# A change to a kernel

A Trainium2 kernel in Tile. Each change is traced through the code before it is run; then its result is given, and at the end why.

## The inputs

From the reference program:

~~~python
D_MODEL = 1024
BATCH = 1
SEQ = 512
DEPTH = 1
GRID_W = 64
CTX_LEN = 256
D_MIX = D_MODEL
GLA_WIDTH = D_MIX // 2
POOL_WIDTH = D_MIX - GLA_WIDTH
GLA_HEADS = 4
GLA_DV = GLA_WIDTH // GLA_HEADS
GLA_DK = GLA_DV // 2
GLA_QK = GLA_HEADS * GLA_DK
GATE_RANK = 16
GATE_NORMALIZER = 16.0
GLA_CHUNK = 64
POOL_GROUPS = 4
POOL_GC = POOL_WIDTH // POOL_GROUPS
POOL_WINDOWS = (2, 4, 8, 16)
N_EXPERTS = 32
TOP_K = 4
D_FF = D_MODEL
SWIGLU_LIMIT = 7.0
SWIGLU_ALPHA = 1.702
EXPERT_BLOCK = 128
N_MOD = 6
EPS = 1e-6
D_IN = 2 * GLA_QK + 2 * GLA_WIDTH + 2 * GATE_RANK + POOL_WIDTH
SPLIT_POINTS = (GLA_QK, 2 * GLA_QK, 2 * GLA_QK + GLA_WIDTH, 2 * GLA_QK + 2 * GLA_WIDTH,
                2 * GLA_QK + 2 * GLA_WIDTH + GATE_RANK, 2 * GLA_QK + 2 * GLA_WIDTH + 2 * GATE_RANK)
DEPTH_2 = 2
MIX_WIDTH = 2 * D_MODEL
FOURIER_WIDTH = MIX_WIDTH // 2
N_FOURIER_GROUPS = 4
FOURIER_GROUP = FOURIER_WIDTH // N_FOURIER_GROUPS
ATTN_WIDTH = MIX_WIDTH - FOURIER_WIDTH
HEAD_DIM = 128
def setup_inputs(seed=0):
    out = dict(first_inputs(seed))
    for name, value in second_inputs(seed + 1).items():
        if name != "x":
            out[name + "_2"] = value
    return out
def setup_inputs(seed=0):
    import zlib
    import numpy as np
    out = dict(_drawn_inputs(seed))
    spreads = {}
    factors = {'norm_mix_w': 4.42,
     'norm_mlp_w': 2.998,
     'gla_norm_w': 7.949,
     'b_router': 4.036,
     'b_gu': 8.0,
     'b_down': 8.0,
     'even_norm_2': 6.114,
     'q_gain_2': 8.0,
     'k_gain_2': 8.0,
     'odd_norm_2': 13.984,
     'gate_a_b_2': 64.0,
     'gate_x_b_2': 62.292,
     'final_norm_2': 7.999,
     'conv_b_2': 6.208}
    for name, (base, spread) in spreads.items():
        noise = np.random.default_rng([zlib.crc32(name.encode()), seed]).standard_normal(out[name].shape)
        drawn = base * np.exp(spread * noise) if base else spread * noise
        out[name] = __import__('jax').numpy.asarray(drawn.astype(out[name].dtype))
    for name, factor in factors.items():
        out[name] = (out[name] * factor).astype(out[name].dtype)
    return out
~~~

## The kernel

This version passes the check below. Parts that the changes do not touch are left out, as marked.

~~~python
from contextlib import ExitStack
import numpy as np
import concourse.bass as bass
import concourse.tile as tile
from concourse import mybir
from concourse._compat import with_exitstack
F32 = mybir.dt.float32
F32R = mybir.dt.float32r
BF = mybir.dt.bfloat16
I32 = mybir.dt.int32
U8 = mybir.dt.uint8
AF = mybir.ActivationFunctionType
OP = mybir.AluOpType
# ... lines 14 to 16 left out
D = 1024
T = 512
NT = 4
KT = 8
EPS = 1e-6
WINDOWS = (2, 4, 8, 16)
NE = 32
# ... lines 24 to 26 left out
SLOTS = 96
# ... lines 28 to 34 left out
def constants():
# ... lines 36 to 68 left out
    for n, w in enumerate(WINDOWS):
        lo = w // 2
        hi = w - 1 - lo
# ... lines 72 to 90 left out
def bcast(ap, n, off=0, parts=128):
    return bass.AP(tensor=ap.tensor, offset=ap.offset + off, ap=[[0, parts], [1, n]])
class Ctx:
    pass
def setup(ctx, tc, I, C, S):
    nc = S.nc = tc.nc
    S.tc, S.I, S.C = tc, I, C
    S.const = ctx.enter_context(tc.tile_pool(name="const", bufs=1, reuse_waits="tile"))
    S.dram = ctx.enter_context(tc.tile_pool(name="scratch", bufs=1, space=DRAM))
    k = S.const.tile([128, K_COLS], F32, name="cst_k")
    nc.sync.dma_start(k, C["cst_k"])
    S.k = k
    S.ident = k[:, K_ID:K_ID + 128]
    S.h2d = S.dram.tile([T, D], F32, name="h2d")
    S.ydr = S.dram.tile([T + SLOTS, D], F32, name="ydr")
    S.mhalf = S.const.tile([128, 8], F32, name="mhalf")
    nc.gpsimd.memset(S.mhalf, -0.5)
    S.vt1 = S.const.tile([128, 128], F32, name="vt1")
# ... lines 109 to 114 left out
    S.act_prev = r.ins
    return r
def split(S, hi, lo, src):
    if S.any:
        S.nc.any.tensor_copy(hi, src)
    else:
        S.nc.scalar.copy(hi, src)
    S.nc.vector.tensor_tensor(lo, src, hi.bitcast(F32), op=OP.subtract)
def mm3(S, ps, lh, ll, rh, rl, start, stop):
    mm = S.nc.tensor.matmul
    mm(ps, lh, rh, start=start, stop=False)
    mm(ps, lh, rl, start=False, stop=False)
    mm(ps, ll, rh, start=False, stop=stop)
class Weights:
    def __init__(self, S, ctx, words, raw, name, order=None):
        self.S, self.words, self.raw = S, words, raw
# ... lines 131 to 135 left out
    def open_parts(self, ctx, parts, name, order=None):
        self.parts, self.m, self.more = parts, 0, None
# ... lines 138 to 141 left out
    def pair(self):
        m = self.m % (self.parts + (self.more is not None))
        self.m += 1
        if m == self.parts:
            return [self.more.tile([128, self.words], F32R, name=n, tag="more" + n) for n in ("whi", "wlo")]
# ... lines 147 to 149 left out
        S = self.S
# ... lines 151 to 164 left out
    def get(self, view, shape):
        S = self.S
        rv = self.early.pop(0) if self.early else self.load(view, shape)
        n = int(np.prod(shape[1:]))
        hi, lo = self.pair()
# ... lines 170 to 181 left out
def phase_a(S):
    nc, tc, I, C = S.nc, S.tc, S.I, S.C
    x, cx = I["x"][0], I["ctx"][0]
    w_ada, w_in = I["w_ada"][0], I["w_in"][0]
    mm = nc.tensor.matmul
    pool = lambda c, name: c.enter_context(tc.tile_pool(name=name, bufs=1, reuse_waits="tile"))
    psum = lambda c, name: c.enter_context(tc.tile_pool(name=name, bufs=1, space=PSUM, reuse_waits="tile"))
    with ExitStack() as ax:
        W = Weights(S, ax, 1024, 4, "a_w")
# ... lines 191 to 200 left out
        adr = S.adr = S.dram.tile([4, D], F32, name="adr")
# ... lines 202 to 230 left out
        def token_major(n, c0, kn, p, tiles, src, ahead=False):
# ... lines 232 to 244 left out
            for k0 in range(0, KT, kn):
                wh, wl = nxt
# ... lines 247 to 280 left out
            bank = lambda name: ps.tile([128, 512], F32, name=name, tag="bank", bufs=8)
# ... lines 282 to 412 left out
        bank = lambda name: ps.tile([128, 512], F32, name=name, tag="g", bufs=4)
# ... lines 414 to 421 left out
        def pools():
            pp.extend(fbank(f"pp{m}") for m in range(4))
            for k0 in (0, 2, 4, 6):
                wh, wl = W.get(cols(1568, 512, k0, 2), [128, 2, 512])
# ... lines 426 to 477 left out
        def decays(i):
            tk = slice(i * 128, (i + 1) * 128)
# ... lines 480 to 508 left out
        def scores(i, E):
            for d in range(2):
                p = bank("pA")
                rows = slice(d * 64, (d + 1) * 64)
                for h in range(4):
                    mm(p[:, h * 128:(h + 1) * 128], E[rows, 1, h, :], E[rows, 0, h, :], start=True, stop=True)
                nc.vector.copy_predicated(Z[:, d], msk[:, d, None, :].to_broadcast([128, 4, 128]),
# ... lines 516 to 522 left out
        for m in range(4):
            act(S, gs[:, m], gs[:, m], AF.Silu)
            nc.vector.tensor_tensor(gs[:, m], gs[:, m], gnw[:, None, :].to_broadcast([128, 4, 128]), op=OP.mult)
        with ExitStack() as a1:
# ... lines 527 to 531 left out
            split(S, wp[:, 0], wp[:, 1], r)
            St = big.tile([128, 8, 4, 128], F32, name="St", tag="xTl")
            prev = None
            for s in range(11):
# ... lines 536 to 539 left out
                for h in range(4):
                    for d, (ti, half) in ((0, cf), (1, cb)):
                        r = slice(half * 64, half * 64 + 64)
                        mm(p[d * 64:(d + 1) * 64, h * 128:(h + 1) * 128], kdec[r, ti, h, d, :],
                           v[r, ti, h * 128:(h + 1) * 128], start=True, stop=True)
                cur = late.tile([128, 4, 128], F32, name="stt", tag="stt", bufs=2)
                if prev is None:
# ... lines 547 to 552 left out
                if s >= 3:
                    nc.scalar.copy(St[0:64, s - 3], cur[0:64])
                    nc.scalar.copy(St[64:128, 10 - s], cur[64:128])
# ... lines 556 to 561 left out
        attend_out(S, ax, fin, big, late, mt, W, bank, fbank, adr, acol, wp, A, v, Q2, St, gs, mTp)
def windows(S, pl, g, pp, mTp):
    nc, C = S.nc, S.C
    def ranges(steps, n):
        need = [(8, 8 + n)]
        for a, b in reversed(steps[1:]):
            lo, hi = need[0]
            need.insert(0, (lo - a, hi + b))
# ... lines 570 to 576 left out
    nc.scalar.copy(P0[:, :, 8:72], pp.rearrange("p (r c) -> p r c", r=8))
    V = pl.tile([128, 16, 64], F32, name="V0", tag="V", bufs=2)
    if g < 3:
        eng.memset(V[:, 0:4, :], 0.0)
        eng.memset(V[:, 12:16, :], 0.0)
    cur = P0
    for l, ((a, b), (lo, hi)) in enumerate(zip(steps, ranges(steps, 64))):
        if l == lv - 1:
            eng.tensor_tensor(V[:, 4:12, :], cur[:, :, lo - a:hi - a], cur[:, :, lo + b:hi + b], op=OP.add)
        else:
            n = pl.tile([128, 8, 80], F32, name="Ph", tag="Ph", bufs=2)
            eng.tensor_tensor(n[:, :, lo:hi], cur[:, :, lo - a:hi - a], cur[:, :, lo + b:hi + b], op=OP.add)
            cur = n
    if g < 3:
        for (a, b), (lo, hi) in zip(steps, ranges(steps, 8)):
            n = pl.tile([128, 16, 64], F32, name="Pv", tag="V", bufs=2)
            lo, hi = lo - 4, hi - 4
            eng.tensor_tensor(n[:, lo:hi, :], V[:, lo - a:hi - a, :], V[:, lo + b:hi + b, :], op=OP.add)
            V = n
        tot = V[:, 4:12, :]
    else:
        for n in (4, 2, 1):
            eng.tensor_tensor(V[:, 4:4 + n, :], V[:, 4:4 + n, :], V[:, 4 + n:4 + 2 * n, :], op=OP.add)
        tot = V[:, 4:5, :].to_broadcast([128, 8, 64])
    m = pl.tile([128, 8, 64], F32, name="mean", tag="mean", bufs=1)
    nc.scalar.dma_start(m.rearrange("p r c -> p (r c)"), bcast(C["cst_rc"], T, off=g * T))
    eng.tensor_tensor(m, tot, m, op=OP.mult)
    eng.tensor_tensor(m, m, P0[:, :, 8:72], op=OP.subtract)
    split(S, mTp[:, 0, g, :], mTp[:, 1, g, :], m.rearrange("p r c -> p (r c)"))
def pool_out(S, wp, bank, g, mTp):
# ... lines 607 to 611 left out
    nc.vector.scalar_tensor_tensor(mTp[:, 1, g, :], p, sc, mTp[:, 0, g, :].bitcast(F32), op0=OP.mult, op1=OP.subtract)
def attend_out(S, ax, fin, big, late, mt, W, bank, fbank, adr, acol, wp, A, v, Q2, St, gs, mTp):
    nc, tc, I = S.nc, S.tc, S.I
    mm = nc.tensor.matmul
# ... lines 616 to 620 left out
    nc.gpsimd.dma_start(g1b, bcast(adr, D, off=0))
    br = fin.tile([128, NE], F32, name="br")
    last = nc.gpsimd.dma_start(br, bcast(I["b_router"], NE))
    with tc.issue_after(last.ins):
        nc.gpsimd.dma_start(S.ydr[T:, :], x[0:SLOTS])
# ... lines 626 to 630 left out
    V = S.V
    for c, val in ((1, None), (2, 1.0)):
        for i in range(NT):
            nc.gpsimd.memset(V[:, i, :, c], 128.0 * i if val is None else val)
    nc.gpsimd.tensor_copy(V[:, :, :, 0], S.k[:, K_P:K_P + 1, None].to_broadcast([128, NT, NE]))
# ... lines 636 to 641 left out
    swr = big.tile([128, 2 * D + KT * NE], F32, name="sw", tag="qk")
    sw = swr[:, 0:2 * D].rearrange("p (a d) -> p a d", a=2)
    wr = swr[:, 2 * D:].rearrange("p (k e) -> p k e", k=KT)
    mTg = mt.tile([128, 2, 4, T], F32R, name="mTg", tag="xTh")
    on = {}
    def attended(i):
        p = bank("po")
        for h in range(4):
            e = slice(h * 128, (h + 1) * 128)
            mm(p[:, e], A[:, i, h, :], v[:, i, e], start=True, stop=False, skip_group_check=True)
            for c in range(2):
                cc = 2 * i + c
                tk = slice(cc * 64, cc * 64 + 64)
                mm(p[c * 64:c * 64 + 64, e], Q2[:, h, tk], St[:, cc, h, :], start=False, stop=True,
# ... lines 656 to 665 left out
    def turned(i):
        p2 = bank("pot")
        for h in range(4):
            nc.tensor.transpose(p2[:, h * 128:(h + 1) * 128], on[i][:, h, :], S.ident)
        tk = slice(i * 128, (i + 1) * 128)
        split(S, mTg[:, 0, :, tk], mTg[:, 1, :, tk], p2.rearrange("p (h t) -> p h t", h=4))
# ... lines 672 to 674 left out
    for h in range(2):
        cells = [fbank("pw") for _ in range(NT)]
        for k0 in (0, 2):
            wh, wl = nxt
# ... lines 679 to 684 left out
            for k in range(2):
                kk = k0 + k
                for i in range(NT):
                    tk = slice(i * 128, (i + 1) * 128)
                    mm3(S, cells[i], mTp[:, 0, kk, tk], mTp[:, 1, kk, tk], wh[:, k, :], wl[:, k, :], kk == 0, kk == 3)
# ... lines 690 to 694 left out
        for i in range(NT):
            add(i, slice(h * 512, (h + 1) * 512), cells[i])
# ... lines 697 to 699 left out
    for h in range(2):
        for k0 in (0, 2):
            r = W.load(wout(k0, h), [128, 2, 512])
            split(S, wo[h][0][:, k0:k0 + 2, :], wo[h][1][:, k0:k0 + 2, :], r)
    nc.gpsimd.dma_start(wr, I["w_router"][0].rearrange("(k p) e -> p k e", p=128))
    p = bank("pbr")
    for k in range(KT):
        mm(p[:, :NE], acol[:, 8 + k:9 + k].to_broadcast([128, 128]), wr[:, k, :], start=k == 0, stop=k == KT - 1)
    nc.vector.tensor_tensor(br, p[:, :NE], br, op=OP.add)
    nc.vector.tensor_tensor(wr, wr, acol[:, 16:24, None].to_broadcast([128, KT, NE]), op=OP.mult)
    plg, hT, ss, h2 = {}, {}, {}, {}
    def projected(i, h):
        tk = slice(i * 128, (i + 1) * 128)
        p = fbank("pw2")
        for k in range(4):
            mm3(S, p, mTg[:, 0, k, tk], mTg[:, 1, k, tk], wo[h][0][:, k, :], wo[h][1][:, k, :], k == 0, k == 3)
        c = slice(h * 512, (h + 1) * 512)
# ... lines 717 to 727 left out
    def scored(i, h):
        if h == 0:
            hT[i] = late.tile([128, KT, 128], F32, name="hT", tag=("Z", "Q2")[i % 2])
            plg[i] = bank("plg")
        p = bank("pht")
        for k in range(4):
            nc.tensor.transpose(p[:, k * 128:(k + 1) * 128], x1[:, i, (h * 4 + k) * 128:(h * 4 + k + 1) * 128], S.ident)
        nc.scalar.copy(hT[i][:, h * 4:h * 4 + 4, :], p.rearrange("p (k t) -> p k t", k=4))
        for k in range(h * 4, h * 4 + 4):
            mm(plg[i][:, :NE], hT[i][:, k, :], wr[:, k, :], start=k == 0, stop=k == KT - 1)
    def routed(i):
        tk = slice(i * 128, (i + 1) * 128)
# ... lines 740 to 743 left out
        nc.vector.scalar_tensor_tensor(lg, plg[i][:, :NE], rs, br, op0=OP.mult, op1=OP.add)
        nc.vector.scalar_tensor_tensor(h2[i], h2[i], rs, sw[:, 0], op0=OP.mult, op1=OP.add)
        S.h2d_last = nc.gpsimd.dma_start(S.h2d[tk, :], h2[i]).ins
        nc.gpsimd.dma_start(S.ydr[tk, :], x1[:, i, :])
        if S.dbg:
            nc.sync.dma_start(S.dbg["logits"][tk, :], lg)
            nc.sync.dma_start(S.dbg["h2"][tk, :], h2[i])
# ... lines 751 to 759 left out
    def weighted(i, lg, m8, nm, e4):
        nc.vector.tensor_scalar(nm[:, 0:1], m8[:, 0:1], -1.0, None, op0=OP.mult)
        act(S, e4, m8[:, 0:4], AF.Exp, bias=nm[:, 0:1], accum_out=nm[:, 1:2])
        wd = fin.tile([128, NE], F32, name="wd", tag="wd", bufs=1)
        act(S, wd, lg, AF.Exp, bias=nm[:, 0:1])
        nc.vector.reciprocal(nm[:, 2:3], nm[:, 1:2])
        nc.vector.scalar_tensor_tensor(wd, wd, nm[:, 2:3], maskb[:, i, :], op0=OP.mult, op1=OP.mult)
        for c in range(3):
            nc.vector.tensor_copy(V[:, i, :, 3 + c], wd)
            if c < 2:
                nc.vector.tensor_tensor(wd, wd, V[:, i, :, 3 + c], op=OP.subtract)
    def placed(i):
        p = bank("ppos")
        for j in range(i + 1):
            mm(p[:, :NE], ltb if j == i else onesb, maskb[:, j, :], start=j == 0, stop=j == i)
# ... lines 775 to 777 left out
    for n, dst in ((1, sw[:, 0]), (2, sw[:, 1])):
        nc.gpsimd.dma_start(dst, bcast(adr, D, off=n * D))
    nmw = late.tile([128, D], F32, name="nmw", tag="E")
    nc.scalar.dma_start(nmw, bcast(I["norm_mlp_w"], D))
# ... lines 782 to 797 left out
    for i in range(NT):
        mm(p[:SLOTS, 0:2], oh0[:, i], V[:, i, 0, 0:2], start=i == 0, stop=i == NT - 1)
    t = late.tile([SLOTS, 2], F32, name="tk0", tag="ss4", bufs=2)
    nc.vector.tensor_copy(t, p[:SLOTS, 0:2])
    S.first = nc.vector.tensor_tensor(S.gi0, t[:, 0:1], t[:, 1:2], op=OP.add).ins
    weighted(NT - 1, *last)
    p = bank("pcnt")
    for j in range(NT):
        mm(p[:, :NE], onesb, maskb[:, j, :], start=j == 0, stop=j == NT - 1)
    nc.vector.tensor_copy(S.cnt, p[:, :NE])
def tables(S, pl, bank, b):
    nc = S.nc
    es = slice(b * 4, b * 4 + 4)
    oh = pl.tile([128, NT, 4, SLOTS], BF, name="oh", tag="oh", bufs=1)
    iota = S.k[:, None, K_IOTA:K_IOTA + SLOTS].to_broadcast([128, 4, SLOTS])
    for i in range(NT):
        nc.vector.tensor_tensor(oh[:, i], iota, S.pos[:, i, es, None].to_broadcast([128, 4, SLOTS]), op=OP.is_equal)
    p = bank("ptab")
    for e in range(4):
        for i in range(NT):
            nc.tensor.matmul(p[:SLOTS, e * 6:e * 6 + 6], oh[:, i, e, :], S.V[:, i, b * 4 + e, :], start=i == 0, stop=i == NT - 1)
    sl = pl.tile([SLOTS, 4, 6], F32, name="sl", tag="sl", bufs=2)
    nc.vector.tensor_copy(sl, p[:SLOTS, 0:24].rearrange("p (e c) -> p e c", e=4))
    t = pl.tile([SLOTS, 4, 4], F32, name="tsl", tag="tsl", bufs=2)
    tok, sct = t[:, :, 0], t[:, :, 1]
    nc.vector.tensor_tensor(tok, sl[:, :, 0], sl[:, :, 1], op=OP.add)
    nc.vector.tensor_copy(S.gi[:, es], tok)
    nc.vector.scalar_tensor_tensor(sct, sl[:, :, 2], S.k[:SLOTS, K_NSLOT:K_NSLOT + 1], tok, op0=OP.mult, op1=OP.add)
    nc.vector.tensor_scalar(S.si[:, es], sct, S.k[:SLOTS, K_SLOT:K_SLOT + 1], None, op0=OP.add)
    nc.vector.tensor_tensor(sct, sl[:, :, 3], sl[:, :, 4], op=OP.add)
    nc.vector.tensor_tensor(S.wt[:, es], sct, sl[:, :, 5], op=OP.add)
# ... lines 829 to 842 left out
    S.over = n, x, j1
def overflow(S, pl, ps, bank, W):
    nc, tc, I = S.nc, S.tc, S.I
    mm = nc.tensor.matmul
    n, x, j1 = S.over
    ow = [t.bitcast(F32) for t in W.pair()]
    with tc.If(n > 0), tc.For_i(0, n):
# ... lines 850 to 862 left out
        nc.sync.dma_start(pe[:, :, None], S.pos[:, :, bass.ds(e, 1)])
        nc.sync.dma_start(ve[:, :, None, :], S.V[:, :, bass.ds(e, 1), :])
        nc.vector.tensor_tensor(be, j1, r[:, 1:2], op=OP.subtract)
        nc.vector.tensor_scalar(be, be, float(SLOTS), None, op0=OP.mult)
        nc.vector.tensor_scalar(pe, pe, be, None, op0=OP.subtract)
        oh = pl.tile([128, NT, 4, SLOTS], BF, name="oh", tag="oh", bufs=1)
        iota = S.k[:, None, K_IOTA:K_IOTA + SLOTS].to_broadcast([128, NT, SLOTS])
        nc.vector.tensor_tensor(oh[:, 0], iota, pe[:, :, None].to_broadcast([128, NT, SLOTS]), op=OP.is_equal)
        p = bank("optab")
        for i in range(NT):
            mm(p[:SLOTS, 0:6], oh[:, 0, i, :], ve[:, i, :], start=i == 0, stop=i == NT - 1)
        sl = pl.tile([SLOTS, 10], F32, name="osl")
        oi = pl.tile([SLOTS, 2], I32, name="ooi")
        nc.vector.tensor_copy(sl[:, 0:6], p[:SLOTS, 0:6])
        nc.vector.tensor_tensor(sl[:, 6:7], sl[:, 0:1], sl[:, 1:2], op=OP.add)
        nc.vector.tensor_copy(oi[:, 0:1], sl[:, 6:7])
        nc.vector.scalar_tensor_tensor(sl[:, 7:8], sl[:, 2:3], S.k[:SLOTS, K_NSLOT:K_NSLOT + 1], sl[:, 6:7],
                                       op0=OP.mult, op1=OP.add)
        nc.vector.tensor_scalar(oi[:, 1:2], sl[:, 7:8], S.k[:SLOTS, K_SLOT:K_SLOT + 1], None, op0=OP.add)
        nc.vector.tensor_tensor(sl[:, 8:9], sl[:, 3:4], sl[:, 4:5], op=OP.add)
        nc.vector.tensor_tensor(sl[:, 9:10], sl[:, 8:9], sl[:, 5:6], op=OP.add)
        xo = pl.tile([SLOTS, D], F32, name="xg", tag="xg", bufs=2)
        nc.gpsimd.indirect_dma_start(out=xo, out_offset=None, in_=S.h2d,
                                     in_offset=bass.IndirectOffsetOnAxis(ap=oi[:, 0:1], axis=0))
        def turned(src, tag):
            t = pl.tile([128, KT, SLOTS], F32, name="o" + tag, tag=tag, bufs=2)
            for h in range(2):
                p = bank("ot")
                for k in range(4):
                    kk = h * 4 + k
                    nc.tensor.transpose(p[:, k * SLOTS:(k + 1) * SLOTS], src[:, kk * 128:(kk + 1) * 128], S.ident[:SLOTS, :SLOTS])
                nc.scalar.copy(t[:, h * 4:h * 4 + 4, :], p[:, :4 * SLOTS].rearrange("p (k t) -> p k t", k=4))
            return t
        def weights(view, n, k):
            w = ow[k % 2][:, :n]
            nc.sync.dma_start(w, view.rearrange("o p c -> (o p) c"))
            return w
        def bias(view, n):
            b = pl.tile([SLOTS, D], F32, name="ob", tag="y", bufs=2)
            nc.sync.dma_start(b, view.to_broadcast([SLOTS, D]))
            return b
        xt = turned(xo, "xTh")
        p = ps.tile([SLOTS, 2048], F32, name="opgu", tag="gu", bufs=1)
        for k in range(KT):
            w = weights(I["w_gu"][0, bass.ds(e, 1), k * 128:(k + 1) * 128, :], 2048, k)
            for c in range(4):
                mm(p[:, c * 512:(c + 1) * 512], xt[:, k, :], w[:, c * 512:(c + 1) * 512], start=k == 0, stop=k == KT - 1)
        g = pl.tile([SLOTS, D], F32, name="g", tag="g", bufs=1)
        u = pl.tile([SLOTS, D], F32, name="u", tag="u", bufs=1)
        nc.vector.tensor_tensor(g, p[:, 0:D], bias(I["b_gu"][0, bass.ds(e, 1), 0:D], 0), op=OP.add)
        nc.vector.tensor_tensor(u, p[:, D:2 * D], bias(I["b_gu"][0, bass.ds(e, 1), D:2 * D], 1), op=OP.add)
        nc.vector.tensor_scalar(g, g, 7.0, None, op0=OP.min)
        nc.scalar.activation(g, g, AF.Silu, scale=ALPHA)
        nc.vector.tensor_scalar(u, u, 7.0, -7.0, op0=OP.min, op1=OP.max)
        nc.vector.scalar_tensor_tensor(u, u, 1.0, g, op0=OP.add, op1=OP.mult)
        nc.vector.tensor_scalar(u, u, 1.0 / ALPHA, None, op0=OP.mult)
        at = turned(u, "xTl")
        p = ps.tile([SLOTS, D], F32, name="opd", tag="dn", bufs=1)
        for k in range(KT):
# ... lines 922 to 929 stand in the diff
    nc, tc, I = S.nc, S.tc, S.I
# ... lines 931 to 938 stand in the diff
        ps = bx.enter_context(tc.tile_pool(name="b_ps", bufs=1, space=PSUM, reuse_waits="tile"))
        def bank(name):
            return ps.tile([128, 512], F32, name=name, tag="tr", bufs=2)
# ... lines 942 to 948 stand in the diff
            gi = S.gi[:, e:e + 1] if gi is None else gi
            S.gathered = nc.gpsimd.indirect_dma_start(out=xg[e], out_offset=None, in_=S.h2d,
                                         in_offset=bass.IndirectOffsetOnAxis(ap=gi, axis=0)).ins
        def turn(src, dst, e, name, bufs, scale=1.0):
            dst[e] = [pl.tile([128, KT, SLOTS], F32R, name=name + n, tag=name + n, bufs=bufs) for n in "hl"]
            for h in range(2):
                p = bank("p" + name)
                for k in range(4):
                    kk = h * 4 + k
                    nc.tensor.transpose(p[:, k * SLOTS:(k + 1) * SLOTS], src[:, kk * 128:(kk + 1) * 128], S.ident[:SLOTS, :SLOTS])
                hi, lo = [t[:, h * 4:h * 4 + 4, :] for t in dst[e]]
                p = p[:, :4 * SLOTS].rearrange("p (k t) -> p k t", k=4)
                if scale == 1.0:
                    split(S, hi, lo, p)
# ... lines 963 to 971 stand in the diff
                for h in (32, 96):
                    nc.vector.tensor_tensor(bt[h:h + 32], br[h:h + 32], bt[h:h + 32].bitcast(F32), op=OP.subtract)
        def gate_up(e, between):
            p = ps.tile([SLOTS, 2048], F32, name="pgu", tag="gu", bufs=1)
            xh, xl = xT.pop(e)
            for k in range(KT):
                if k in between:
                    between[k]()
                wh, wl = held.pop(0) if held else W.get(I["w_gu"][0, e, k * 128:(k + 1) * 128, :], [128, 2048])
                for a, w in ((xh, wh), (xh, wl), (xl, wh)):
                    for c in range(4):
# ... lines 983 to 989 stand in the diff
            u = pl.tile([SLOTS, D], F32, name="u", tag="u", bufs=1)
            nc.vector.tensor_scalar(g, p[:, 0:D], 7.0, None, op0=OP.min)
            nc.scalar.activation(g, g, AF.Silu, scale=ALPHA)
            nc.vector.tensor_scalar(u, p[:, D:2 * D], 7.0, -7.0, op0=OP.min, op1=OP.max)
            nc.vector.scalar_tensor_tensor(u, u, 1.0, g, op0=OP.add, op1=OP.mult)
# ... lines 995 to 1002 stand in the diff
                               [128, 2, D])
                for k in range(2):
# ... lines 1005 to 1013 stand in the diff
        ahead = [I["w_gu"][0, e, k * 128:(k + 1) * 128, :] for e in range(2) for k in range(KT)]
# ... lines 1015 to 1031 stand in the diff
        held = [W.get(I["w_gu"][0, 0, k * 128:(k + 1) * 128, :], [128, 2048]) for k in range(HN)]
# ... lines 1033 to 1043 stand in the diff
                ac[e] = swiglu(e, p)
                if e == 6:
                    vectors(S, pl, bank)
                if e + 2 < NE:
                    gather(e + 2)
            if e > 0:
                down(e - 1)
            if e < NE:
                turn(ac.pop(e), aT, e, "aT", 1, 1.0 / ALPHA)
def turned(S, pl, bank, xT, i, xn):
    nc = S.nc
    tk = slice(i * 128, (i + 1) * 128)
    for h in range(2):
        p = bank("pxn")
        for k in range(4):
            c = slice((h * 4 + k) * 128, (h * 4 + k + 1) * 128)
            nc.tensor.transpose(p[:, k * 128:(k + 1) * 128], xn[:, c], S.ident)
        split(S, xT[0][:, h * 4:h * 4 + 4, tk], xT[1][:, h * 4:h * 4 + 4, tk], p.rearrange("p (k t) -> p k t", k=4))
def project_tm(S, W, bank, w, xT, c0, n=512):
    p = [bank("pjt") for _ in range(NT)]
    kn = 1024 // n
    for k0 in range(0, KT, kn):
        wh, wl = W.get(w[k0 * 128:(k0 + kn) * 128, c0:c0 + n].rearrange("(k p) c -> p k c", p=128), [128, kn, n])
        for k in range(kn):
            kk = k0 + k
            for m in range(NT):
                c = slice(m * 128, (m + 1) * 128)
                mm3(S, p[m][:, :n], xT[0][:, kk, c], xT[1][:, kk, c], wh[:, k, :], wl[:, k, :], kk == 0, kk == KT - 1)
    return p
def project_fm(S, W, bank, w, xT, c0, nt=1, between=lambda: None):
    p = [bank("pjf") for _ in range(2)]
    ks = []
    for k0 in range(0, KT, 4):
        ks.append(W.get(w[k0 * 128:(k0 + 4) * 128, c0:c0 + 256].rearrange("(k p) c -> p k c", p=128), [128, 4, 256]))
    for t in range(nt):
        tk = slice(t * T // nt, (t + 1) * T // nt)
        if t == 1:
            between()
        for kk in range(KT):
            wh, wl = ks[kk // 4]
            for m in range(2):
                c = slice(m * 128, (m + 1) * 128)
                mm3(S, p[m][:, tk], wh[:, kk % 4, c], wl[:, kk % 4, c], xT[0][:, kk, tk], xT[1][:, kk, tk],
                    kk == 0, kk == KT - 1)
    return p
def mixed(S, pl, bufs, src):
    sh = pl.tile([128, T], F32R, name="sh", tag="sh", bufs=bufs)
    sl = pl.tile([128, T], F32R, name="sl", tag="sl", bufs=bufs)
    split(S, sh, sl, src)
    return sh, sl
class OutProj:
    def __init__(self, S, W, banks, w, src, cells, first, last):
        self.S, self.W, self.w, self.src = S, W, w, src
        self.p = banks and dict(zip(cells, banks))
        self.cells, self.first, self.last = cells, first, last
    def go(self, k, wh, wl, sh, sl, c):
        i, h = c
        tk, cs = slice(i * 128, (i + 1) * 128), slice(h * 512, (h + 1) * 512)
        mm3(self.S, self.p[c], sh[:, tk], sl[:, tk], wh[:, cs], wl[:, cs], k == self.first, k == self.last)
    def parts(self, pl, k, tags, bufs):
        sh, sl = [pl.tile([128, T], F32R, name="s" + n, tag=t, bufs=bufs) for n, t in zip("hl", tags)]
        split(self.S, sh, sl, self.src[:, k, :])
        return sh, sl
    def run(self, pl, ks, tags=("sh", "sl"), bufs=3):
        for k in ks:
            wh, wl = self.W.get(self.w[k * 128:(k + 1) * 128, :], [128, D])
            sh, sl = self.parts(pl, k, tags, bufs)
            for c in self.cells:
                self.go(k, wh, wl, sh, sl, c)
    def by_cell(self, pl, ks, done=lambda c: None):
        held = []
        for k in ks:
            r = self.W.load(self.w[k * 128:(k + 1) * 128, :], [128, D])
            wh, wl = [pl.tile([128, D], F32R, name="wk" + n, tag="wk" + n, bufs=len(ks)) for n in "hl"]
            split(self.S, wh, wl, r)
            held.append((k, wh, wl, *self.parts(pl, k, ("kh", "kl"), len(ks))))
# ... lines 1120 to 1124 left out
    nc, I = S.nc, S.I
# ... lines 1126 to 1133 left out
def vectors(S, pl, bank):
# ... lines 1135 to 1139 left out
    for src, dst, n in ((r2, S.v2, 112), (r3, S.v3, 80)):
        p = bank("pvt")
        nc.tensor.transpose(p[:, :n], src, S.ident[:n, :n])
# ... lines 1143 to 1161 left out
    nc.vector.tensor_scalar(S.spp, s, 8.0, None, op0=OP.mult)
def spectra_loads(S, W, fpl):
    nc, I, C = S.nc, S.I, S.C
# ... lines 1165 to 1172 left out
def spectra(S, W, ws, bank, tmp, fw):
    nc = S.nc
    dc = W.get(None, [128, 2, 512])
    S.gd = S.dram.tile([4, 256, 512], F32, name="gd")
    out = []
    for g in range(4):
        if g % 2 == 0:
            wc = [ws[:, g * 2 + n:g * 2 + n + 2] for n in (0, 2)]
            split(S, *wc, fw[g // 2])
            wc = [t.rearrange("p g (k c) -> p g k c", k=2) for t in wc]
        o = tmp[:, g * 2:g * 2 + 2, :]
        for m in range(2):
            p = bank("pG")
            for cs in range(2):
                for k in range(2):
                    c = slice(cs * 256 + m * 128, cs * 256 + (m + 1) * 128)
                    mm3(S, p[:, cs * 256:(cs + 1) * 256], dc[0][:, k, c], dc[1][:, k, c], wc[0][:, g % 2, k, :],
                        wc[1][:, g % 2, k, :], k == 0, k == 1)
            nc.scalar.copy(o[:, m, :], p)
        out.append(o)
    return out
def fourier(S, W, bank, bank2, fin, ds, mix, gates):
    nc, tc, I, C = S.nc, S.tc, S.I, S.C
    with ExitStack() as fx:
        pl = fx.enter_context(tc.tile_pool(name="f_pool", bufs=1, reuse_waits="tile"))
        for m in range(8 - 2 * len(gates)):
            act(S, mix[:, m, :], mix[:, m, :], AF.Silu)
        def channels(g):
            fi = [pl.tile([128, 2, T], F32R, name="fi" + n, tag="fi" + n, bufs=2) for n in "hl"]
            split(S, fi[0], fi[1], fin[:, g * 2:g * 2 + 2, :])
            Gh, Gl = W.get(S.gd[g].rearrange("(k p) c -> p k c", p=128), [128, 2, 512])
            Y = [pl.tile([128, 2, 2, 256], F32R, name="Y" + n, tag="Y" + n, bufs=2) for n in "hl"]
            for cs in range(2):
                p = bank("pY")
                c = slice(cs * 256, cs * 256 + 256)
                for i in range(2):
                    tk = slice(cs * 256 + i * 128, cs * 256 + i * 128 + 128)
                    for k in range(2):
                        mm3(S, p[:, i * 256:(i + 1) * 256], fi[0][:, k, tk], fi[1][:, k, tk], Gh[:, k, c], Gl[:, k, c],
                            k == 0, k == 1)
                split(S, Y[0][:, cs], Y[1][:, cs], p.rearrange("p (i c) -> p i c", i=2))
            p = bank("pyt")
            for m in range(2):
                c = slice(m * 128, (m + 1) * 128)
# ... lines 1217 to 1224 left out
        def positions(g, Y, yt):
            for m in range(2):
                pe, po = bank2("pEv"), bank2("pOd")
                c = slice(m * 128, (m + 1) * 128)
                for p, cs, dcs in ((pe, 0, slice(0, 258)), (po, 1, slice(258, 514))):
                    for k in range(2):
                        nn = dcs.stop - dcs.start
                        mm3(S, p[:, :nn], Y[0][:, cs, k, c], Y[1][:, cs, k, c], ds[0][:, k, dcs], ds[1][:, k, dcs],
                            k == 0, k == 1)
                ev = pl.tile([128, 258], F32, name="ev", tag="ev", bufs=2)
                for a in range(2):
                    act(S, ev[:, a::2], pe[:, a:258:2], AF.Identity, bias=yt[:, m, a:a + 1])
# ... lines 1237 to 1239 left out
                nc.vector.tensor_tensor(fm[:, 257:512], ev[:, 255:0:-1], po[:, 255:0:-1], op=OP.subtract)
# ... lines 1241 to 1249 left out
def rotary_loads(S, tpl, pl):
    nc, I, C = S.nc, S.I, S.C
    tabs = []
    for n, gname in enumerate(("q_gain_2", "k_gain_2")):
# ... lines 1254 to 1256 left out
        nc.sync.dma_start(gb.rearrange("p a b c -> p (a b c)"), bcast(I[gname], 128))
# ... lines 1258 to 1267 left out
def attention(S, W, bank, bank2, w, xT, pk, mix, fin, ds, tabs, tpl, late):
    nc, tc, I, C = S.nc, S.tc, S.I, S.C
    scale = 128.0 ** -0.5
    with ExitStack() as tx:
        pl = tx.enter_context(tc.tile_pool(name="t_pool", bufs=1, reuse_waits="tile"))
        kT = [pl.tile([128, 2, T], F32R, name="kT" + n) for n in "hl"]
        vv = [pl.tile([128, NT, 256], F32R, name="vv" + n) for n in "hl"]
        def rotate(p, nh, i, tab, ss):
# ... lines 1276 to 1281 left out
            cos = tab[:, i, 0, None, :].to_broadcast([128, nh, 128])
            nc.vector.tensor_tensor(a, pv, cos, op=OP.mult)
            for ax in range(2):
                o = slice(ax * 64, ax * 64 + 64)
                src = pv[:, :, o].rearrange("p h (b c) -> p h b c", b=2)[:, :, ::-1, :]
                sin = tab[:, i, 1, o].rearrange("p (b c) -> p b c", b=2)[:, None].to_broadcast([128, nh, 2, 32])
# ... lines 1288 to 1290 left out
        def queries(pq):
            qT = [pl.tile([128, 4, T], F32R, name="qT" + n, tag="qT" + n, bufs=1) for n in "hl"]
            qs = pl.tile([128, NT, 4], F32, name="qs", tag="qs", bufs=2)
            for i in range(NT):
                tk = slice(i * 128, (i + 1) * 128)
# ... lines 1296 to 1298 left out
                for h in range(4):
                    nc.tensor.transpose(p[:, h * 128:(h + 1) * 128], a[:, h, :], S.ident)
                split(S, qT[0][:, :, tk], qT[1][:, :, tk], p.rearrange("p (h t) -> p h t", h=4))
# ... lines 1302 to 1304 left out
        def head(kv, h, qT, qs):
            PT = [q.tile([128, NT, T], F32R, name="PT" + n, tag="PT" + n, bufs=1) for n, q in (("h", tpl), ("l", pl))]
            for i in range(NT):
                tk = slice(i * 128, (i + 1) * 128)
                p = bank2("psc")
                mm3(S, p, qT[0][:, h, tk], qT[1][:, h, tk], kT[0][:, kv, :], kT[1][:, kv, :], True, True)
# ... lines 1311 to 1314 left out
                act(S, P, p, AF.Exp, scale=qs[:, i, h:h + 1], bias=mx[:, 1:2], accum_out=mx[:, 2:3])
# ... lines 1316 to 1318 left out
                for k in range(4):
                    nc.tensor.transpose(p2[:, k * 128:(k + 1) * 128], P[:, k * 128:(k + 1) * 128], S.ident)
                split(S, PT[0][:, :, tk], PT[1][:, :, tk], p2.rearrange("p (k t) -> p k t", k=4))
            p = bank2("ppv")
            for k in range(4):
                c = slice(kv * 128, (kv + 1) * 128)
# ... lines 1325 to 1327 left out
        for i in range(NT):
            tk = slice(i * 128, (i + 1) * 128)
            split(S, vv[0][:, i, :], vv[1][:, i, :], pk[i][:, 256:512])
# ... lines 1331 to 1336 left out
            for h in range(2):
                nc.tensor.transpose(p[:, h * 128:(h + 1) * 128], a[:, h, :], S.ident)
            split(S, kT[0][:, :, tk], kT[1][:, :, tk], p[:, :256].rearrange("p (h t) -> p h t", h=2))
# ... lines 1340 to 1344 left out
        def extra(n):
            p = project_fm(S, W, bank, w, xT, n * 256)
            for m in range(2):
                if n < 4:
                    folded(fin[:, n * 2 + m, :], p[m])
                elif n < 8 - late:
                    nc.scalar.copy(mix[:, (n - 4) * 2 + m, :], p[m])
                else:
                    act(S, mix[:, (n - 4) * 2 + m, :], p[m], AF.Silu)
        def folded(dst, p):
            u = pl.tile([128, 256], F32, name="fold", tag="fold", bufs=2)
            nc.scalar.copy(u, p[:, 256:512])
            nc.scalar.copy(dst[:, 0:512:256], p[:, 0:512:256])
            for o, op in ((0, OP.add), (256, OP.subtract)):
                nc.vector.tensor_tensor(dst[:, o + 1:o + 256], p[:, 1:256], u[:, 255:0:-1], op=op)
        for k in range(2):
            r = W.load(C["cst_dft"][k * 128:(k + 1) * 128, :], [128, 514])
            split(S, ds[0][:, k, :], ds[1][:, k, :], r)
# ... lines 1363 to 1373 left out
def rglru(S, W, bank, bank2, pl, xT, y, tail, between):
    nc, tc, I = S.nc, S.tc, S.I
    w = I["odd_w_in_2"][0]
    def inputs(g):
        xcs = []
        for m2 in range(2):
            px = project_fm(S, W, bank, w, xT, g * 512 + m2 * 256, nt=2 if g == 0 else 1,
                            between=between if g + m2 == 0 else lambda: None)
            for m in range(2):
# ... lines 1383 to 1386 left out
                nc.scalar.activation(xc, p, AF.Identity, scale=cw(2), bias=S.v2[:, 64 + b:65 + b])
                for j, o, r in ((0, slice(2, T), slice(0, T - 2)), (1, slice(1, T), slice(0, T - 1)),
                                (3, slice(0, T - 1), slice(1, T))):
# ... lines 1390 to 1392 left out
    def gate_weights(g):
        gw = []
        for d in range(2):
# ... lines 1396 to 1401 left out
            split(S, *t, r)
# ... lines 1403 to 1410 left out
    for g in range(4):
# ... lines 1412 to 1414 left out
        for m in range(4):
# ... lines 1416 to 1419 left out
            split(S, xh, xl, xc)
            for d in range(2):
                out = []
                for n in range(2):
# ... lines 1424 to 1427 left out
                    act(S, t, p, AF.Sigmoid, bias=S.v3[:, o:o + 1])
# ... lines 1429 to 1457 left out
def phase_c(S, out):
    nc, tc, I = S.nc, S.tc, S.I
    S.act_prev = None
    xd = S.dram.tile([T, D], F32, name="xd")
    with ExitStack() as cx:
        W = Weights(S, cx, 1024, 5, "c_w")
# ... lines 1464 to 1469 left out
        def parts(px):
            return [px.tile([128, KT, T], F32R, name="xT" + n) for n in "hl"]
        with ExitStack() as px1:
# ... lines 1473 to 1480 left out
            fpl = px1.enter_context(tc.tile_pool(name="c_fin", bufs=1, reuse_waits="tile"))
# ... lines 1482 to 1487 left out
            with ExitStack() as lx:
                xT = parts(lx.enter_context(tc.tile_pool(name="c_xT", bufs=1, reuse_waits="tile")))
                tpl = lx.enter_context(tc.tile_pool(name="c_tab", bufs=1, reuse_waits="tile"))
                with ExitStack() as nx:
# ... lines 1492 to 1502 left out
                    def keys(i):
                        tk = slice(i * 128, (i + 1) * 128)
                        pk.append((bank, bank, half[0], half[0])[i]("pk"))
                        for k in range(KT):
                            wh, wl = [t[:, k % 2, :] for t in kvw[k // 2]]
                            mm3(S, pk[i], xT[0][:, k, tk], xT[1][:, k, tk], wh, wl, k == 0, k == KT - 1)
                    for i in range(NT):
                        tk = slice(i * 128, (i + 1) * 128)
# ... lines 1511 to 1535 left out
                ds = [fpl.tile([128, 2, 514], F32R, name=n, tag=n) for n in ("dsh", "dsl")]
# ... lines 1537 to 1539 left out
        xT = parts(xpool.enter_context(tc.tile_pool(name="c_xT2", bufs=1, reuse_waits="tile")))
        ps = cx.enter_context(tc.tile_pool(name="c_ps2", bufs=1, space=PSUM, reuse_waits="tile"))
        bank = lambda name: ps.tile([128, 512], F32, name=name, tag="pj", bufs=4)
# ... lines 1543 to 1621 left out
def tile_kernel(ctx: ExitStack, tc, I, C, out, dbg=None, stages="abc"):
    S = Ctx()
    S.dbg = dbg
    S.dbg_a = "a" in stages
    S.ctx = ctx
    S.act_prev, S.any = None, False
    setup(ctx, tc, I, C, S)
    S.v2 = S.const.tile([128, 112], F32, name="v2")
    S.v3 = S.const.tile([128, 80], F32, name="v3")
    S.spn = S.const.tile([128, 32], F32, name="spn")
    S.spp = S.const.tile([128, 32], F32, name="spp")
    with ExitStack() as rx:
        rt = rx.enter_context(tc.tile_pool(name="routing", bufs=1, side="right", reuse_waits="tile"))
        S.V = rt.tile([128, NT, NE, 6], BF, name="V")
        S.pos = rt.tile([128, NT, NE], F32, name="pos")
        S.cnt = rt.tile([128, NE], F32, name="cnt")
        S.gi0 = rt.tile([SLOTS, 1], I32, name="gi0")
# ... lines 1639 to 1643 left out
        pl = ctx.enter_context(tc.tile_pool(name="dbg", bufs=1))
# ... lines 1645 to 1660 left out
    arrays, I, C = {}, {}, {}
# ... lines 1662 to 1672 left out
~~~

## The check

Each version is built for the chip and then run in the instruction-level simulator with its race detector on. The run must end, and the outputs must be finite and agree with the reference within bounds. A version can fail by a data race, a semaphore race, a deadlock, NaN or inf, wrong values, a read of memory that it has not written, or a refusal by the build. The simulator fills memory that was never written with NaN and refuses most reads of bytes that still belong to an earlier tile. Tile gives a tile its slot at its first write; tiles of one tag take their slots in the order in which the code first writes them, while other ready work may be reordered; a deadlock over slots is found when the kernel is built. The race detector takes semaphore waits and drains, with what follows from them, as order. Queue order serves between TensorE's matmuls and transposes, except in the row-tile case below; on another engine it does not order a compute instruction's write after an earlier compute instruction's read, whatever the distance. It also counts as data races, when nothing orders them, two engines on one PSUM bank and 32-partition quadrant, reads included; two matmuls from different row tiles of one tiling mode into one bank and quadrant; and two Pool instructions in which different Q7 cores both read or both write the same 16 partitions, the cores being counted from each operand's start partition. A wait on an engine's compute instruction covers its earlier compute instructions. Most reads of SBUF or PSUM bytes last written under another tensor's name are refused, padding included.

## Change 1, to the kernel above

~~~diff
--- before.py
+++ after.py
@@ -922,8 +922,7 @@
             w = weights(I["w_down"][0, bass.ds(e, 1), k * 128:(k + 1) * 128, :], D, k)
             for c in range(2):
                 mm(p[:, c * 512:(c + 1) * 512], at[:, k, :], w[:, c * 512:(c + 1) * 512], start=k == 0, stop=k == KT - 1)
-        nc.vector.tensor_tensor(g, p, bias(I["b_down"][0, bass.ds(e, 1), :], 2), op=OP.add)
-        nc.vector.scalar_tensor_tensor(g, g, sl[:, 9:10], S.g2b, op0=OP.mult, op1=OP.mult)
+        nc.vector.scalar_tensor_tensor(g, p, sl[:, 9:10], S.g2b[:SLOTS], op0=OP.mult, op1=OP.mult)
         nc.gpsimd.indirect_dma_start(out=S.ydr, out_offset=bass.IndirectOffsetOnAxis(ap=oi[:, 1:2], axis=0),
                                      in_=g, in_offset=None, compute_op=OP.add)
 def phase_b(S):
@@ -931,8 +930,9 @@
     mm = nc.tensor.matmul
     with ExitStack() as bx:
         bp = bx.enter_context(tc.tile_pool(name="b_bias", bufs=1, reuse_waits="tile"))
-        bt = bp.tile([128, 1536], F32R, name="bt")
-        br = bp.tile([128, 1536], F32, name="br")
+        bt = bp.tile([128, D], F32R, name="bt")
+        br = bp.tile([128, D], F32, name="br", tag="br")
+        dr = bp.tile([128, D], F32, name="dr")
         W = Weights(S, bx, 2048, 9, "b_w", (2, 3, 0, 1, 4, 5, 8, 6, 7))
         W.open_parts(bx, 4, "b_wp", (0, 1, 2, 3, 4, 7, 6, 5))
         pl = bx.enter_context(tc.tile_pool(name="b_pool", bufs=1, reuse_waits="tile"))
@@ -942,7 +942,7 @@
         S.gi = pl.tile([SLOTS, NE], I32, name="gi")
         S.si = pl.tile([SLOTS, NE], I32, name="si")
         S.wt = pl.tile([SLOTS, NE], F32, name="wt")
-        S.g2b = pl.tile([SLOTS, D], F32, name="g2b")
+        S.g2b = pl.tile([128, D], F32, name="g2b")
         xg, xT, aT, ac = {}, {}, {}, {}
         def gather(e, gi=None):
             xg[e] = pl.tile([SLOTS, D], F32, name="xg", tag="xg", bufs=2)
@@ -963,9 +963,40 @@
                 else:
                     nc.scalar.mul(hi, p, scale)
                     nc.vector.scalar_tensor_tensor(lo, p, scale, hi.bitcast(F32), op0=OP.mult, op1=OP.subtract)
-        def bias(p, e, c, b, start, stop):
-            lhs = sel[:, b // 3, e:e + 1].to_broadcast([128, SLOTS])
-            mm(p[:, c * 512:(c + 1) * 512], lhs, bt[:, b % 3 * 512:(b % 3 + 1) * 512], start=start, stop=stop)
+        def bias(p, e, c):
+            r = slice(c // 2 * 64, c // 2 * 64 + 64)
+            lhs = sel[r, c // 2, e:e + 1].to_broadcast([64, SLOTS])
+            mm(p[:, c * 512:(c + 1) * 512], lhs, bt[r, c % 2 * 512:(c % 2 + 1) * 512], start=False, stop=True)
+        def down_biases():
+            bd = bp.tile([128, D], F32R, name="bd", tag="br")
+            hi = slice(64, 128)
+            nc.scalar.copy(bd[hi], dr[hi])
+            nc.vector.tensor_tensor(bd[96:128], dr[96:128], bd[96:128].bitcast(F32), op=OP.subtract)
+            yield
+            w = pl.tile([128, NT, 128], F32, name="wexp", tag="u", bufs=1)
+            nc.vector.memset(w, 0.0)
+            for n in (64, 96):
+                nc.vector.tensor_tensor(w[:, :, n:n + 32], S.V[:, :, :, 3], S.V[:, :, :, 4], op=OP.add)
+                nc.vector.tensor_tensor(w[:, :, n:n + 32], w[:, :, n:n + 32], S.V[:, :, :, 5], op=OP.add)
+            p = bank("pwx")
+            for i in range(NT):
+                nc.tensor.transpose(p[:, i * 128:(i + 1) * 128], w[:, i], S.ident)
+            wT = pl.tile([128, 2, T], F32R, name="wT", tag="y", bufs=2)
+            split(S, wT[hi, 0], wT[hi, 1], p[hi])
+            yield
+            for i in range(NT):
+                t = pl.tile([128, D], F32, name="yb", tag="y", bufs=2)
+                tk = slice(i * 128, (i + 1) * 128)
+                for h in range(2):
+                    c = slice(h * 512, (h + 1) * 512)
+                    p = bank("pyb")
+                    mm(p, wT[hi, 0, tk], bd[hi, c], start=True, stop=False)
+                    mm(p, wT[64:96, 1, tk], bd[64:96, c], start=False, stop=True)
+                    nc.vector.tensor_tensor(t[:, c], p, S.g2b[:, c], op=OP.mult)
+                    if h == 0:
+                        yield
+                nc.gpsimd.dma_start(S.ydr[tk, :], t, accum_op=OP.add)
+                yield
         def biases():
             with tc.issue_after(S.first):
                 nc.scalar.copy(bt, br)
@@ -983,7 +1014,7 @@
                         mm(p[:, c * 512:(c + 1) * 512], a[:, k, :], w[:, c * 512:(c + 1) * 512],
                            start=k == 0 and w is wh and a is xh, stop=False)
             for c in range(4):
-                bias(p, e, c, c, False, True)
+                bias(p, e, (c & 1) * 2 + c // 2)
             return p
         def swiglu(e, p):
             g = pl.tile([SLOTS, D], F32, name="g", tag="g", bufs=1)
@@ -995,8 +1026,6 @@
             return u
         def down(e):
             p = ps.tile([SLOTS, D], F32, name="pd", tag="dn", bufs=1)
-            for c in range(2):
-                bias(p, e, c, 4 + c, True, False)
             ah, al = aT.pop(e)
             for k0 in range(0, KT, 2):
                 wh, wl = W.get(I["w_down"][0, e, k0 * 128:(k0 + 2) * 128, :].rearrange("(k p) c -> p k c", p=128),
@@ -1005,9 +1034,9 @@
                     for a, w in ((ah, wh), (ah, wl), (al, wh)):
                         for c in range(2):
                             mm(p[:, c * 512:(c + 1) * 512], a[:, k0 + k, :], w[:, k, c * 512:(c + 1) * 512],
-                               start=False, stop=k0 + k == KT - 1 and a is al)
+                               start=k0 + k == 0 and w is wh and a is ah, stop=k0 + k == KT - 1 and a is al)
             y = pl.tile([SLOTS, D], F32, name="y", tag="y", bufs=2)
-            nc.vector.scalar_tensor_tensor(y, p, S.wt[:, e:e + 1], S.g2b, op0=OP.mult, op1=OP.mult)
+            nc.vector.scalar_tensor_tensor(y, p, S.wt[:, e:e + 1], S.g2b[:SLOTS], op0=OP.mult, op1=OP.mult)
             nc.gpsimd.indirect_dma_start(out=S.ydr, out_offset=bass.IndirectOffsetOnAxis(ap=S.si[:, e:e + 1], axis=0),
                                          in_=y, in_offset=None, compute_op=OP.add)
         sel = pl.tile([128, 2, NE], F32R, name="sel")
@@ -1015,17 +1044,16 @@
         W.ahead(ahead[:SH], [128, 2048])
         with tc.issue_after(W.last):
             for h in range(0, 64, 32):
-                bgu, bdn = I["b_gu"][0], I["b_down"][0]
-                nc.sync.dma_start(br[h:h + 32], bgu[:, 0:1536])
-                nc.sync.dma_start(br[64 + h:96 + h, 0:512], bgu[:, 1536:2048])
-                nc.sync.dma_start(br[64 + h:96 + h, 512:1536], bdn)
+                for n in range(2):
+                    nc.sync.dma_start(br[n * 64 + h:n * 64 + h + 32], I["b_gu"][0][:, n * D:(n + 1) * D])
+                nc.sync.dma_start(dr[64 + h:96 + h], I["b_down"][0])
         S.ahead = W.last
         with tc.issue_after(S.h2d_last):
             W.ahead(ahead[SH:AH], [128, 2048], nc.gpsimd)
         nc.vector.tensor_copy(sel.rearrange("p h e -> p (h e)"), S.k[:, K_SEL:K_SEL + 64])
         gather(0, S.gi0)
         with tc.issue_after(S.gathered):
-            nc.gpsimd.dma_start(S.g2b, bcast(S.adr, D, off=3 * D, parts=SLOTS))
+            nc.gpsimd.dma_start(S.g2b, bcast(S.adr, D, off=3 * D))
         with tc.issue_after(S.gathered):
             overflows(S, pl)
         overflow(S, pl, ps, bank, W)
@@ -1033,11 +1061,14 @@
         tables(S, pl, bank, 0)
         gather(1)
         turn(xg.pop(0), xT, 0, "xT", 2)
+        more = down_biases()
         for e in range(NE + 1):
             if e < NE:
                 between = {BK: biases} if e == 0 else {}
                 if e % 4 == 0 and e // 4 + 1 < NE // 4:
                     between[TK] = lambda: tables(S, pl, bank, e // 4 + 1)
+                if 9 <= e < 20:
+                    between[3] = lambda: next(more, None)
                 if e + 1 < NE:
                     between[XK] = lambda: turn(xg.pop(e + 1), xT, e + 1, "xT", 2)
                 p = gate_up(e, between)
~~~

### Trace

1. The hunks, in order.
- `overflow`: drops the `b_down` add; `g` is made from PSUM `p`, `sl[:, 9:10]`, `S.g2b[:SLOTS]`.
- Pool `b_bias`: `bt` and `br` shrink to [128, 1024]; `br` gets tag "br"; new `dr` [128, 1024].
- `S.g2b` grows from 96 to 128 partitions.
- `bias` becomes a 64-row matmul, `start=False, stop=True`; new generator `down_biases` with `bd` (tag "br"), `wexp` (tag "u", bufs 1), `wT` and `yb` (tag "y", bufs 2), banks of tag "tr" (bufs 2), and an accumulating DMA into `S.ydr`.
- `gate_up`: bias order `(c & 1) * 2 + c // 2`.
- `down`: bias matmuls removed; the first weight matmul takes `start`.
- `y` uses `S.g2b[:SLOTS]`.
- New loads of `br` and `dr`; `g2b` is broadcast to 128 partitions.
- `between[3]` steps the generator for e = 9 to 19.

2. Bias layout. The loads put `b_gu[:, 0:1024]` on `br` rows 0-31 and 32-63, and `b_gu[:, 1024:2048]` on rows 64-95 and 96-127. `biases` copies to `bt` and turns rows 32-63 and 96-127 into the low parts. Chunk c reads rows `c // 2 * 64` onward, columns `c % 2 * 512`. c=0 gives gu 0:512, c=1 gives 512:1024, c=2 gives 1024:1536, c=3 gives 1536:2048, which matches `p[:, c*512:(c+1)*512]`. The old `sel[:, b // 3, e]` selected the top half for index 0 and the bottom half for index 1, so `sel[r, c // 2, e]` on the matching 64 rows holds the same ones. Values agree.

3. Bias row tiles. The order for c = 0..3 is 0, 2, 1, 3: row tiles 0, 64, 0, 64. `pgu` is [96, 2048] fp32, 8 KiB, four banks, and each chunk is its own bank. No two 64-row matmuls from different row tiles meet in one bank. The earlier writes to each bank are full 128-row matmuls, another tiling mode. The next expert's `start` clears the bank anew.

4. `down`. `start=k0 + k == 0 and w is wh and a is ah` holds for the first triple member at k=0, for c=0 and c=1, one per bank. Each group opens with one start, as the Trainium skill's page "PSUM — Partial Sum Buffer" requires of a group's first matmul.

5. Generator count. Yields: one after `bd`, one after `wT`, two per i for four i, ten in all. e runs 9..19, eleven calls; the eleventh ends the generator and returns None. So e=9 makes `bd`, e=10 makes `wexp` and `wT`, e=11 does i=0 h=0, e=12 does i=0 h=1 and the DMA, and e=18 ends i=3. The values of BK, TK and XK are left out; whether one equals 3 and replaces this entry is not shown.

6. Tag "br", one slot. `br` is last read in `biases` at e=0; `bd` is first written at e=9, same 4096 bytes per partition. `bd[64:128]` is copied from `dr[64:128]`, which the loads fill with `b_down` on rows 64-95 and 96-127. Only rows 64-128 of `bd` and `dr` are read. Both inputs of the subtract start at partition 96.

7. Tag "u", one slot. `wexp` is [128, 4, 128] fp32, 2048 bytes, under the 4096 of `u`. At e=10, k=3, `u(9)` was consumed by `turn(ac.pop(9), ...)` at the end of trip 9. `wexp` is read by four transposes in the same step, before `swiglu(10)` writes `u(10)`. The memset covers all columns, so the transposes read written bytes. `p` rows 64-95 and 96-127 both hold the weight per expert and token.

8. The product. `wT[hi, 0]` times `bd[hi]` gives wh·bh + wh·bl; `wT[64:96, 1]` times `bd[64:96]` adds wl·bh. Both matmuls start at partition 64, one with 64 rows and one with 32. They share the starting row and write one bank in queue order. The sum over all experts covers overflow tokens as well, which fits the removed add in `overflow`. `S.g2b` is loaded on all 128 partitions before `S.g2b[:, c]` is read.

9. Tag "y", two slots. Who holds them? All users take 4096 bytes: `y`, `wT` [128, 2, 512] float32r, `yb`, and `ob` of `overflow`. First writes in code order:
- trip 9 ends with `down(8)`: `y(8)`;
- trip 10, k=3: `wT`. It is read by the matmuls of every step up to e=18, so it holds one slot to then;
- trip 10, after `gate_up`: `down(9)` writes `y(9)` in the other slot, freed when its scatter DMA completes;
- trip 11, k=3: `t = yb(0)`, first written by `tensor_tensor(t[:, c], ...)` for h=0, takes the slot after `y(9)`; then `yield`;
- trip 11, after `gate_up`: `down(10)` writes `y(10)`;
- trip 12, k=3: `yb(0)` h=1 is written and the DMA to `S.ydr[0:128]` reads it.
At `y(10)` both slots are held: `wT` until e=18, `yb(0)` until its DMA from trip 12.

10. Can `yb(0)` finish ahead of `y(10)`? The h=1 work needs `wT`, `bd`, `g2b`, and a bank `pyb` of tag "tr". It does not read `y(10)`, and ready work may be reordered. The constraint is the tag order. Tag "tr" first writes from trip 11, k=3 on include, in this order: `pyb`(i0,h0), the `pxT` banks for e=12 (before or after, by XK), then after `down(10)` the two `paT` banks of `turn(ac.pop(11), aT, 11, "aT", 1, ...)`, then `pyb`(i0,h1). So `pyb`(i0,h1) comes after both `paT(11)` banks and needs one of the two slots free.

11. What does `paT(11)` need? Its transposes read `u(11)`, from `swiglu(11)` on `pgu(11)`, with no link to `y(10)`. Its readers write `aT(11)`, tags "aTh" and "aTl" with one slot, held by `aT(10)` until the matmuls of `down(10)` end. Those write `pd(10)`, tag "dn", one slot, free once `y(9)` was computed. `y(9)` precedes `yb(0)` and gets its slot. So `down(10)`'s matmuls run, `aT(11)` is written, both `paT(11)` banks free, and `pyb`(i0,h1) gets a bank. The `pxT` banks need the `xT` slot of an expert whose `gate_up` is already complete. No cycle closes: `yb(0)` h=1 and its DMA can be placed ahead of `y(10)`, which then takes the slot. `pd(10)` merely waits; `down(11)` follows it.

12. Later trips. `y(11)` follows `y(10)` in the one free slot. `yb(1)` at e=13 blocks `y(12)`; `pyb`(i1,h1) follows `paT(13)`, needing `down(12)`'s matmuls, needing `y(11)`, which precedes `yb(1)`. The last: `yb(3)` at e=17 blocks `y(16)` and resolves likewise through `y(15)`. `tables` banks at e=12 and 16 use tags "oh", "sl", "tsl" only.

13. `S.ydr` accumulation. The direct DMA is issued from gpsimd, as the Trainium skill's page "DMA: Bandwidth & Descriptors" requires for accumulate; it warns that overlapping accumulates lose additions without a completion wait. `S.ydr` is a tile, and each indirect scatter names all of it, so Tile sets completion waits in code order. The DMA of `yb(0)` is traced in trip 12, after the scatter `indirect_dma_start(out=S.ydr, ..., in_=y)` of `down(10)` in trip 11, and overlaps it on rows 0-127. So it must wait for that scatter. This corrects steps 11 and 12, which let the DMA go early.

14. The cycle. `y(10)` needs a slot; `yb(0)` frees its slot only after its DMA; that DMA waits on the scatter of `y(10)`; the scatter reads `y(10)`. The other slot is `wT`, read up to i=3 h=1, whose tile `yb(3)` comes after `y(10)` in tag order. Neither slot can free.

15. Weighing. Layouts, starts and reads hold. Space changes little: `b_bias` goes from 12288 to 12288 bytes. The slot cycle on tag "y" at trips 11-12 holds on every schedule, and a slot deadlock is found at build. It outranks the unseen key values of step 5. The forecast is a deadlock.

Verdict before the run: it deadlocks (chance of passing: 10 in 100).

### Result

The version deadlocked.

~~~text
DeadlockException: Deadlock detected!
Tile y_6238 (needed by I-6239, InstTensorScalarPtr from kernel.py::1039) is waiting for a slot of tag 'y' (without tag= or offset=, a tile's tag is its name) of pool 'b_pool' (bufs=2); all of that tag's slots are held by wT_5768, yb_6040.
Tile oh_8527 (needed by I-8528, InstTensorTensor from kernel.py::814) is waiting for a slot of tag 'oh' (without tag= or offset=, a tile's tag is its name) of pool 'b_pool' (bufs=1); all of that tag's slots are held by oh_7405.
Tile xg_7014 (needed by I-7017, InstDMACopy from kernel.py::950) is waiting for a slot of tag 'xg' (without tag= or offset=, a tile's tag is its name) of pool 'b_pool' (bufs=2); all of that tag's slots are held by xg_6466, xg_6740.
Tile pd_6470 (needed by I-6477, InstMatmult from kernel.py::1036) is waiting for a slot of tag 'dn' of pool 'b_ps' (bufs=1); all of that tag's slots are held by pd_6165.
Tile aTh_6548 (needed by I-6555, InstActivation from kernel.py::964) is waiting for a slot of tag 'aTh' (without tag= or offset=, a tile's tag is its name) of pool 'b_pool' (bufs=1); all of that tag's slots are held by aTh_6243.
Tile pyb_6620 (needed by I-6621, InstMatmult from kernel.py::993) is waiting for a slot of tag 'tr' of pool 'b_ps' (bufs=2); all of that tag's slots are held by paT_6550, paT_6557.
Tile whi_6567 (needed by I-6569, InstTensorCopy from kernel.py::121) is waiting for a slot of tag 'part1' of pool 'b_wp' (bufs=1); all of that tag's slots are held by whi_6473.
Tile whi_6585 (needed by I-6587, InstTensorCopy from kernel.py::121) is waiting for a slot of tag 'part2' of pool 'b_wp' (bufs=1); all of that tag's slots are held by whi_6491.
Tile whi_6603 (needed by I-6605, InstTensorCopy from kernel.py::121) is waiting for a slot of tag 'part3' of pool 'b_wp' (bufs=1); all of that tag's slots are held by whi_6509.
[cut]
~~~

## Trying a fix

Step 14 found this fault: `y_6238` at `kernel.py::1039` is the tile of `down(10)`, and the two holders of tag `y`, `wT_5768` and `yb_6040`, are its `wT` and `yb(0)`. The repair takes the long-lived `wT` off that tag; `dr` is dead once `bd` is made.

~~~diff
--- before.py
+++ after.py
@@ -933,5 +933,5 @@
         bt = bp.tile([128, D], F32R, name="bt")
         br = bp.tile([128, D], F32, name="br", tag="br")
-        dr = bp.tile([128, D], F32, name="dr")
+        dr = bp.tile([128, D], F32, name="dr", tag="dr")
         W = Weights(S, bx, 2048, 9, "b_w", (2, 3, 0, 1, 4, 5, 8, 6, 7))
         W.open_parts(bx, 4, "b_wp", (0, 1, 2, 3, 4, 7, 6, 5))
@@ -982,5 +982,5 @@
             for i in range(NT):
                 nc.tensor.transpose(p[:, i * 128:(i + 1) * 128], w[:, i], S.ident)
-            wT = pl.tile([128, 2, T], F32R, name="wT", tag="y", bufs=2)
+            wT = bp.tile([128, 2, T], F32R, name="wT", tag="dr")
             split(S, wT[hi, 0], wT[hi, 1], p[hi])
             yield
~~~

`wT` takes 4096 bytes in the slot of `dr`, whose last reads make `bd` one step earlier, so space stays equal. With `yb(0)` in one slot of tag `y`, `y(10)` takes the other after the scatter of `y(9)`; the DMA of `yb(0)` follows the scatter of `y(10)`, and later trips repeat this. What remains is a race or value fault behind the deadlock, mainly in the mixed 64-row and 32-row matmuls, which seems unlikely. Chance of passing: 83 in 100.

The patched version passed the check.

The pass bears out the diagnosis; the equal slot size follows from the shapes. The patch cures the fault: a whole slot of tag "y" again turns over between experts. It gives up no part of the change; `wT` only waits for the reads of `dr`, which come a step earlier. Removing the `yield` after h=0 could also break the cycle, but that was not run. The mixed row tiles passed the race detector; the patched version was not run on a chip.

## Why change 1 failed

The rule comes from the code and the message: a tile keeps its slot until its last access, here a read, is done, and a DMA that reads it may itself wait on another tile's scatter into `S.ydr`. The message does not name that wait. In the printed lines, before the change only `y` in `down` and the short-lived tiles of `overflow` used tag "y", and no reader of a holder waited on a later `y`.

On a chip. The build stops while the instructions are being ordered, so no program exists and nothing reaches a chip.

The trace in hindsight. The forecast was right. Steps 9, 13 and 14 decided it, naming both holders.

Step 11, "No cycle closes", is false: the DMA of `yb(0)` follows the scatter of `y(10)`. Step 12's "resolves likewise" falls with it; step 13 corrected both. Step 12, "`tables` banks ... use tags "oh", "sl", "tsl" only", is false: `ptab` has tag "tr".

Step 2 rested on the unprinted `K_SEL` constant; the patched version keeps those lines and passes. Step 5 left BK, TK and XK open, though only XK could replace the entry: BK is set at e=0 alone, and TK is set before `between[3]`; the two holders in the message show that `between[3]` ran. Step 13's ordering on `S.ydr` was inferred; the message fits it without naming it. The runs showed no second fault.

To carry over. When a change puts a long-lived tile, or one held across a `yield`, on a tag that a loop already cycles, count the live tiles against `bufs` at each first write. Then follow each holder's last reader, including DMAs ordered behind earlier writes to the same DRAM tile, to see whether it waits on the tile that needs the slot.
